# A change to a kernel

A Trainium2 kernel in raw Bass. Each change is traced through the code before it is run; then its result is given, and at the end why.

## The inputs

From the reference program:

~~~python
D_MODEL = 1024
BATCH = 1
SEQ = 256
DEPTH = 1
HEAD_DIM_A = 64
N_HEADS_A = 8
WIDTH_A = N_HEADS_A * HEAD_DIM_A
DILATED_BRANCHES = ((128, 1), (512, 4), (2048, 16))
N_HEADS_B = 8
QK_NOPE_DIM = 64
QK_ROPE_DIM = 32
V_HEAD_DIM = 64
QK_HEAD_DIM_B = QK_NOPE_DIM + QK_ROPE_DIM
Q_LORA_RANK = 768
KV_LORA_RANK = 256
WIDTH_B = N_HEADS_B * V_HEAD_DIM
ROPE_THETA = 10000.0
MIX_WIDTH = WIDTH_A + WIDTH_B
D_FF = 4 * D_MODEL
REL_BUCKETS = 32
REL_MAX_DIST = 2048
Q_BLOCK = 128
EPS = 1e-6
IN_SPLITS = (WIDTH_A, WIDTH_A, WIDTH_A, Q_LORA_RANK, KV_LORA_RANK, QK_ROPE_DIM)
IN_WIDTH = sum(IN_SPLITS)
DEPTH_2 = 2
PLE_DIM = 256
N_HEADS = 16
HEAD_DIM = 64
ATT_DIM = N_HEADS * HEAD_DIM
NSA_KV_HEADS = 4
NSA_KV_DIM = NSA_KV_HEADS * HEAD_DIM
CMP_BLOCK = 32
CMP_STRIDE = 16
CMP_HIDDEN = 256
SEL_BLOCK = 64
SEL_TOPN = 16
WINDOW = 512
NSA_Q_BLOCK = 64
NSA_PROJ = ATT_DIM + 6 * NSA_KV_DIM + 3 * N_HEADS
MOBA_KV_HEADS = 4
MOBA_KV_DIM = MOBA_KV_HEADS * HEAD_DIM
MOBA_BLOCK = 256
def setup_inputs(seed=0):
    out = dict(first_inputs(seed))
    for name, value in second_inputs(seed + 1).items():
        if name != "x":
            out[name + "_2"] = value
    return out
def setup_inputs(seed=0):
    import zlib
    import numpy as np
    out = dict(_drawn_inputs(seed))
    spreads = {}
    factors = {'qnorm_a_g': 4.199,
     'knorm_a_g': 4.011,
     'cq_norm_g': 5.852,
     'ckv_norm_g': 3.437,
     'qnorm_b_g': 3.586,
     'knorm_b_g': 3.232,
     'ln_ple_2': 5.016,
     'a_q_norm_2': 6.274,
     'a_k_norm_2': 4.851,
     'a_ck_pos_2': 7.173,
     'kv_norm_2': 3.31,
     'k_norm_shared_2': 5.31,
     'b_q_norm_2': 5.324,
     'moe_b_group_2': 6.15,
     'moe_b_expert_2': 3.996}
    for name, (base, spread) in spreads.items():
        noise = np.random.default_rng([zlib.crc32(name.encode()), seed]).standard_normal(out[name].shape)
        drawn = base * np.exp(spread * noise) if base else spread * noise
        out[name] = jnp.asarray(drawn.astype(out[name].dtype))
    for name, factor in factors.items():
        out[name] = (out[name] * factor).astype(out[name].dtype)
    return out
~~~

## The kernel

This version passes the check below. Parts that the changes do not touch are left out, as marked.

~~~python
import math
import numpy as np
TOKENS, TILES, P = 256, 2, 128
D_MODEL, KB = 1024, 8
HEADS_A, DIM_A = 8, 64
Q_RANK, KV_RANK, NOPE, ROPE = 768, 256, 64, 32
DIM_B = NOPE + ROPE
IN_WIDTH = 3 * HEADS_A * DIM_A + Q_RANK + KV_RANK + ROPE
NSA_WIDTH = 1024 + 6 * 256 + 48
HEADS, KV_HEADS, DIM = 16, 4, 64
N_CMP, CMP_PAD = 15, 16
EXPERTS, GROUPS, PER_GROUP = 32, 4, 8
# ... lines 13 to 16 left out
UNITS, RAW, UNIT = 32, 3, 3072
# ... lines 18 to 34 left out
def route_table():
    t = np.zeros((P, ROUTE_WIDTH), np.float32)
    def put(name, value, rows=P):
        at, width = ROUTE[name]
        t[:rows, at:at + width] = value
# ... lines 40 to 57 left out
def constant_table():
    t = np.zeros((P, TABLE_WIDTH), np.float32)
    def put(name, value, rows=P):
        at, width = TABLE[name]
        t[:rows, at:at + width] = value.reshape(rows, width)
# ... lines 63 to 90 left out
def build_program(nc, a, out):
# ... lines 92 to 110 left out
    rows = sb("rows", [P, TILES, D_MODEL])
# ... lines 112 to 120 left out
    stat = sb("stat", [P, 1400])
# ... lines 122 to 127 left out
    parts = nc.alloc_sbuf_tensor_at("parts", [P, 2, 2, UNIT], F32R, offset=region + RAW * UNIT * 4)
# ... lines 129 to 184 left out
    rope_tmp = rows[:, 1, 0:512].rearrange("p (x h d) -> p x h d", x=4, h=8)
# ... lines 186 to 222 left out
    x_split, x_high_made = sem("x_split"), sem("x_high_made")
    in_high, in_split, down_high, down_split = (sem(n) for n in ("in_high", "in_split", "down_high", "down_split"))
    cleared = sem("cleared")
    squares_summed, roots_taken, rooted = (sem(n) for n in ("squares_summed", "roots_taken", "rooted"))
# ... lines 227 to 229 left out
    dve_step, pool_step, mix_step = sem("dve_step"), sem("pool_step"), sem("mix_step")
# ... lines 231 to 250 left out
    logits_made, shifted, exped, cw_ready = (sem(n) for n in ("logits_made", "shifted", "exped", "cw_ready"))
# ... lines 252 to 295 left out
        layer = len(unit_at) - 1
# ... lines 297 to 312 left out
    def linear(w, k, n_cols, operand, dest, kind, norm=None, norm_part=0):
# ... lines 314 to 319 left out
        for width in wide:
            group = []
            for t in range(TILES):
                engine = "dve" if kind == "add" or (kind == "copy" and t == 1) else "act"
                took[engine] += 1
                group.append(dict(m=len(lins), width=width, t=t, operand=operand, dest=dest[:, t, c0:c0 + width],
                                  kind=kind, engine=engine, took=took[engine],
                                  scale=norm and norm["parts"][norm_part][3]["scale"][:, t:t + 1],
                                  rooted=norm and norm["rooted"] + norm_part + 1))
# ... lines 329 to 375 left out
    def root(n, dim, n_part=P):
# ... lines 377 to 379 left out
        roots.append(dict(m=len(roots), sum=v[0], root=v[1], mean=v[2], tmp=v[3], first=v[4], scale=v[5], dim=dim))
# ... lines 381 to 383 left out
    def scales(r, lo, n):
        return r["scale"].rearrange("p (t h) -> p t h", t=TILES)[:, :, lo:lo + n]
    norms = []
    def norm(sources):
        n = dict(m=len(norms), parts=[(s, d, w, root(TILES, w)) for s, d, w in sources],
                 sums=sum(len(x["parts"]) for x in norms) * TILES,
                 rooted=sum(len(x["parts"]) for x in norms))
        norms.append(n)
        return n
    n_mix = norm([(h, rows, D_MODEL)])
# ... lines 394 to 396 left out
    n_lat = norm([(proj[:, :, 1536:2304], rows[:, :, 0:Q_RANK], Q_RANK),
                  (proj[:, :, 2304:2560], rows[:, :, Q_RANK:Q_RANK + KV_RANK], KV_RANK)])
# ... lines 399 to 414 left out
    n_ffn = norm([(h, rows, D_MODEL)])
    t_ffn = turn(h, KB, [(x_high, gains["norm_ffn_g"], x_low)])
    units()
    n_nsa = norm([(h, rows, D_MODEL)])
# ... lines 419 to 433 left out
    n_moe, t_moe = [None, None], [None, None]
    n_ple, t_ple, t_embed, l_embed, l_gate = ([None, None] for _ in range(5))
    def moe_and_ple(layer):
        n_moe[layer] = norm([(h, rows, D_MODEL)])
# ... lines 438 to 441 left out
        n_ple[layer] = norm([(h, rows, D_MODEL)])
# ... lines 443 to 446 left out
    n_moba = norm([(h, rows, D_MODEL)])
# ... lines 448 to 467 left out
    def core(heads_here, at, gate=None, add=False):
# ... lines 469 to 511 left out
    def act_norm(act, n):
        for i, (src, dest, width, r) in enumerate(n["parts"]):
# ... lines 514 to 518 left out
    def act_root(act, r):
        nc.scalar.activation(r["root"], r["sum"], ACT.Sqrt, scale=1.0 / r["dim"],
# ... lines 521 to 526 left out
    def dve_root(dve, r, signal=None):
# ... lines 528 to 533 left out
        last = nc.vector.tensor_tensor(r["scale"], r["first"], r["tmp"], ALU.mult)
# ... lines 535 to 538 left out
    def dve_norm(dve, n):
        for i, (src, dest, _, r) in enumerate(n["parts"]):
            dve_root(dve, r, rooted)
# ... lines 542 to 553 left out
    def take_turn(eng, jobs, engine):
        for j in jobs:
# ... lines 556 to 562 left out
            if "heads" in j:
# ... lines 564 to 566 left out
                if engine == "act":
                    last = nc.scalar.copy(to, src) if gain is None else nc.scalar.activation(to, src, ACT.Copy,
                                                                                             scale=gain)
# ... lines 570 to 574 left out
            for d in j["dests"]:
                dest, gain = d[0], d[1]
                if gain is None:
# ... lines 578 to 581 left out
                    elif split:
                        last = nc.vector.tensor_tensor(d[2][:, j["j"]:j["j"] + 2, :], src, to, ALU.subtract)
# ... lines 584 to 586 left out
                for kk in range(2):
                    k = j["j"] + kk
                    src = bank[:, b, kk * 256:kk * 256 + 256]
                    if engine == "act":
                        last = nc.scalar.activation(dest[:, k, :], src, ACT.Copy, scale=gain[:, k:k + 1])
                    elif split:
                        last = nc.vector.scalar_tensor_tensor(out=d[2][:, k, :], in0=src, scalar=gain[:, k:k + 1],
                                                              in1=dest[:, k, :], op0=ALU.mult, op1=ALU.subtract)
# ... lines 595 to 619 left out
    def split(eng, number, engine):
# ... lines 621 to 631 left out
        else:
            eng.wait_ge(weights_high, number + 1)
            nc.vector.tensor_tensor(low, raw_weights, high, ALU.subtract).then_inc(weights_split, 1)
# ... lines 635 to 638 left out
    def take_linear(eng, jobs, engine):
        for group in zip(jobs[0::2], jobs[1::2]):
# ... lines 641 to 643 left out
            for j in group:
# ... lines 645 to 647 left out
                if j["rooted"]:
                    eng.wait_ge(rooted, j["rooted"])
# ... lines 650 to 652 left out
                elif j["kind"] == "gate":
                    nc.scalar.activation(j["dest"], src, ACT.Sigmoid, scale=j["scale"]).then_inc(act_took, 1)
                elif j["rooted"] and engine == "act":
                    nc.scalar.activation(j["dest"], src, ACT.Copy, scale=j["scale"]).then_inc(act_took, 1)
                elif j["rooted"]:
                    nc.vector.tensor_scalar(j["dest"], src, j["scale"], None, ALU.mult).then_inc(dve_took, 1)
# ... lines 659 to 667 left out
    def scale_heads(engine, view, scale, signal):
        n, d = view.shape[2], view.shape[3]
        for t in range(TILES):
            last = engine.tensor_tensor(view[:, t], view[:, t], scale[:, t].unsqueeze(2).to_broadcast([P, n, d]),
# ... lines 672 to 708 left out
    def dve_latent_sums(dve):
# ... lines 710 to 714 left out
        dve_link(dve, nc.vector.tensor_reduce(r_bk["sum"], rows[:, 0, :].rearrange("p (h d) -> p h d", d=64), AX.X,
# ... lines 716 to 832 left out
    def dve_shift_compressed(dve):
# ... lines 834 to 836 left out
        nc.vector.tensor_tensor(rows_, rows_, c_share[:, :].unsqueeze(2).to_broadcast([P, TILES * HEADS, CMP_PAD]),
                                ALU.subtract).then_inc(c_shifted, 1)
# ... lines 839 to 926 left out
    def pe_in(pe, u, i=0):
# ... lines 928 to 931 left out
        for k in range(KB):
            for n, (w, x) in enumerate(((HIGH, x_high), (HIGH, x_low), (LOW, x_high))):
                mm = nc.tensor.matmul(bank[:, b, 0:256], parts[:, u % 2, w, k * P:(k + 1) * P], x[:, k, :],
                                      start=k == 0 and n == 0, stop=k == KB - 1 and n == 2)
        mm.then_inc(hid_made, 1)
    def pe_down(pe, u, i=0):
        pe.wait_ge(down_split, OPEN + u + 1 + i * BODY)
        pe.wait_ge(hid_ready, u + 1 + i * BODY)
        for t in range(TILES):
            for x, w in ((HIGH, HIGH), (HIGH, LOW), (LOW, HIGH)):
                for half in range(2):
                    mm = nc.tensor.matmul(bank[:, 2 * t + half, :], hid_parts[:, u % 2, x, t * P:(t + 1) * P],
                                          parts[:, u % 2, w, 2048 + half * 512:2048 + (half + 1) * 512],
                                          start=False, stop=False, skip_group_check=True)
        mm.then_inc(down_made, 1)
    def pe_units(pe):
        with pe.Fori(0, ROUNDS) as i:
            for u in range(BODY):
                pe_in(pe, u + 1, i)
                pe_down(pe, u, i)
        for u in range(ROUNDS * BODY, UNITS):
            if u + 1 < UNITS:
                pe_in(pe, u + 1)
            pe_down(pe, u)
    def bent_rows(u):
        return junk[:, 256 + (u % 2) * 256:512 + (u % 2) * 256]
    def act_high_in(act, u, i=0):
        act.wait_ge(in_landed[u % RAW], in_landed_at(u) + i * (BODY // RAW * 16))
        nc.scalar.copy(parts[:, u % 2, HIGH, 0:1024], raw[:, u % RAW, 0:1024]).then_inc(in_high, 1)
    def act_high_down(act, u, i=0):
        act.wait_ge(down_landed[u % RAW], down_landed_at(u) + i * (BODY // RAW * 16))
        act.wait_ge(down_made, OPEN + u - 1 + i * BODY)
        nc.scalar.copy(parts[:, u % 2, HIGH, 2048:3072], raw[:, u % RAW, 2048:3072]).then_inc(down_high, 1)
    def act_first_units(act):
        act_high_in(act, 0)
        act_high_down(act, 0)
        act_high_in(act, 1)
    def act_units(act):
        def step(u, i=0, last=UNITS):
            act.wait_ge(hid_made, u + 1 + i * BODY)
            nc.scalar.activation(bent_rows(u), bank[:, 4 + u % 2, 0:256], ACT.Relu).then_inc(bent, 1)
            if u + 2 < last:
                act_high_in(act, u + 2, i)
            if u + 1 < last:
                act_high_down(act, u + 1, i)
        with act.Fori(0, ROUNDS) as i:
            for u in range(BODY):
                step(u, i)
        for u in range(ROUNDS * BODY, UNITS):
            step(u)
    def dve_low_in(dve, u, i=0):
        dve.wait_ge(in_high, u + 1 + i * BODY)
        nc.vector.tensor_tensor(parts[:, u % 2, LOW, 0:1024], raw[:, u % RAW, 0:1024], parts[:, u % 2, HIGH, 0:1024],
                                ALU.subtract).then_inc(in_split, 1)
    def dve_low_down(dve, u, i=0):
        dve.wait_ge(down_high, u + 1 + i * BODY)
        nc.vector.tensor_tensor(parts[:, u % 2, LOW, 2048:3072], raw[:, u % RAW, 2048:3072],
                                parts[:, u % 2, HIGH, 2048:3072], ALU.subtract).then_inc(down_split, 1)
    def dve_units(dve):
        def step(u, i=0):
            dve.wait_ge(bent, u + 1 + i * BODY)
            rows_here = bent_rows(u)
            nc.vector.tensor_tensor(rows_here, rows_here, rows_here, ALU.mult).then_inc(hid_scaled, 1)
            dve.wait_ge(hid_scaled, u + 1 + i * BODY)
            dve.wait_ge(down_made, OPEN + u - 1 + i * BODY)
            nc.vector.tensor_copy(hid_parts[:, u % 2, HIGH, :], rows_here).then_inc(hid_high, 1)
            dve.wait_ge(hid_high, u + 1 + i * BODY)
            nc.vector.tensor_tensor(hid_parts[:, u % 2, LOW, :], rows_here, hid_parts[:, u % 2, HIGH, :],
                                    ALU.subtract).then_inc(hid_ready, 1)
            if u + 2 < UNITS:
                dve_low_in(dve, u + 2, i)
            if u + 1 < UNITS:
                dve_low_down(dve, u + 1, i)
        with dve.Fori(0, ROUNDS) as i:
            for u in range(BODY):
                step(u, i)
        for u in range(ROUNDS * BODY, UNITS):
            step(u)
        r = n_ffn["parts"][0][3]
        dve.wait_ge(rooted, n_ffn["rooted"] + 1)
        dve_link(dve, nc.vector.tensor_tensor(r["mean"], r["scale"], r["scale"], ALU.mult))
        scale = r["mean"]
        dve.wait_ge(down_made, OPEN + UNITS)
        for t in range(TILES):
            for half in range(2):
                cols = h[:, t, half * 512:(half + 1) * 512]
                nc.vector.scalar_tensor_tensor(out=cols, in0=bank[:, 2 * t + half, :], scalar=scale[:, t:t + 1],
                                               in1=cols, op0=ALU.mult, op1=ALU.add).then_inc(units_added, 1)
    def wait_units_added(eng, s):
        eng.wait_ge(units_added, 4 * (s + 1))
    def pool_clear_acc(pool, layer):
        wait_took(pool, l_nsa_o if layer == 0 else l_moba_o)
        nc.gpsimd.memset(acc, 0.0).then_inc(acc_zeroed, 1)
# ... lines 1025 to 1044 stand in the diff
    def pe_route(pe, layer):
        for t in range(TILES):
            for k in range(KB):
                mm = nc.tensor.matmul(bank[:, 0, t * 64:t * 64 + 36], turned_x[:, k, t * P:(t + 1) * P],
                                      route_w[:, layer, k, :], start=k == 0, stop=k == KB - 1)
        mm.then_inc(logits_made, 1)
    def pe_places(pe, layer):
        pe.wait_ge(chosen_made, layer + 1)
        for t in range(TILES):
            mm = nc.tensor.matmul(bank[0:EXPERTS, 1, 0:2], chosen[:, t, :], table_of("ones")[:, 0:2], start=t == 0,
                                  stop=t == 1)
        mm.then_inc(counted, 1)
        nc.tensor.matmul(bank[:, 2, 0:64], table_of("before"), chosen[:, :, :].rearrange("p t e -> p (t e)"), start=True,
                         stop=False, skip_group_check=True)
        nc.tensor.matmul(bank[:, 2, 32:64], table_of("ones"), chosen[:, 0, :], start=False, stop=False,
                         skip_group_check=True)
        pe.wait_ge(counts_ready, layer + 1)
        nc.tensor.matmul(bank[:, 2, 0:64], counts[:, :], table_of("first", EXPERTS), start=False, stop=True,
                         skip_group_check=True)
        nc.tensor.matmul(bank[:, 2, 64:128], counts[:, :], table_of("bounds", EXPERTS), start=True, stop=True,
                         skip_group_check=True).then_inc(slots_made, 1)
    def pe_gather(pe, layer):
        pe.wait_ge(x_split, TILES * (layer + 1))
        pe.wait_ge(place_made, layer + 1)
        for k in range(KB):
            if k >= 4:
                pe.wait_ge(sorted_ready, KB * layer + k - 3)
            for t in range(TILES):
                for x in (high_rows, low_rows):
                    mm = nc.tensor.matmul(bank[:, 4 + k % 4, :], x[:, t, k, :], place[:, t, :],
                                          start=t == 0 and x is high_rows, stop=t == 1 and x is low_rows)
            mm.then_inc(gathered, 1)
    def pe_shares(pe, layer):
        pe.wait_ge(cw_ready, layer + 1)
        for q in range(SORT_TILES):
            for t in range(TILES):
                mm = nc.tensor.matmul(bank[:, 3, q * EXPERTS:(q + 1) * EXPERTS],
                                      place[:, t, q * P:(q + 1) * P].bitcast(F32), cw[:, t, :], start=t == 0,
                                      stop=t == 1)
        mm.then_inc(shares_made, 1)
    def pe_flip_places(pe, layer):
        for q in range(SORT_TILES):
            for t in range(TILES):
                mm = nc.tensor.transpose(bank[:, q // 2, (q % 2) * 256 + t * P:(q % 2) * 256 + (t + 1) * P],
                                         place[:, t, q * P:(q + 1) * P].bitcast(F32), ident)
        mm.then_inc(place_flipped, 1)
    def act_sort(act, layer):
        for k in range(KB):
            act.wait_ge(gathered, KB * layer + k + 1)
            nc.scalar.activation(sorted_x[:, k, :], bank[:, 4 + k % 4, :], ACT.Copy,
                                 scale=gains[f"ln_ffn{layer}"][:, k:k + 1]).then_inc(sorted_ready, 1)
        act.wait_ge(sorted_ready, KB * (layer + 1))
    def act_block_x(act, layer, b):
        if b < EXPERTS:
            at = act.value_load(steps_i[0:1, b:b + 1], min_val=0, max_val=SORT_TILES - 1) * P
        else:
            at = (b - EXPERTS + 1) * P
        nc.scalar.copy(block_x[:, b % 2], sorted_x[:, :, ds(at, P)]).then_inc(ex_copied, 1)
    def act_experts(act, layer):
        first = BLOCKS * layer
        act.wait_ge(steps_ready, layer + 1)
        act_block_x(act, layer, 0)
        act_block_x(act, layer, 1)
        act.wait_ge(place_flipped, layer + 1)
        for half in range(2):
            nc.scalar.copy(place_turned[:, 2 * half:2 * half + 2, :].rearrange("p q n -> p (q n)"),
                           bank[:, half, :]).then_inc(place_kept, 1)
        for b in range(BLOCKS):
            act.wait_ge(ex_up, first + b + 1)
            nc.scalar.activation(silus[:, b % 2, :], bank[:, 4 + b % 2, 0:P], ACT.Silu).then_inc(ex_silu, 1)
            if b + 2 < BLOCKS:
                act_block_x(act, layer, b + 2)
            act.wait_ge(ex_turned, first + b + 1)
            nc.scalar.copy(hidTs[:, b % 2, :], bank[:, 6 + b % 2, 0:P]).then_inc(ex_kept, 1)
        for q in range(SORT_TILES):
            if q == 0:
                act.wait_ge(ex_added, first + BLOCKS)
            nc.scalar.copy(acc_high[:, q, :], acc[:, q * D_MODEL:(q + 1) * D_MODEL]).then_inc(acc_rounded, 1)
    def pe_experts(pe, layer):
        first = BLOCKS * layer
# ... lines 1125 to 1173 left out
    def dve_experts(dve, layer):
# ... lines 1175 to 1200 left out
        for q in range(SORT_TILES):
            dve.wait_ge(acc_rounded, SORT_TILES * layer + q + 1)
            v.tensor_tensor(acc_low[:, q, :], acc[:, q * D_MODEL:(q + 1) * D_MODEL], acc_high[:, q, :],
                            ALU.subtract).then_inc(acc_split, 1)
# ... lines 1205 to 1215 left out
    def dve_route(dve, layer):
# ... lines 1217 to 1223 left out
        scale = n_moe[layer]["parts"][0][3]["scale"]
        dve.wait_ge(logits_made, layer + 1)
        for t in range(TILES):
            link(v.scalar_tensor_tensor(out=rt[:, t, 0:36], in0=bank[:, 0, t * 64:t * 64 + 36], scalar=scale[:, t:t + 1],
                                        in1=route_b[:, layer, :], op0=ALU.mult, op1=ALU.add))
        link(v.tensor_reduce(c1(36), rt[:, :, 0:4], AX.X, ALU.max))
        v.tensor_tensor(rt[:, :, 40:44], rt[:, :, 0:4], wide(c1(36), 4), ALU.subtract).then_inc(shifted, 1)
# ... lines 1231 to 1249 left out
        v.tensor_tensor(rt[:, :, 48:56], rt[:, :, 88:96], wide(c1(46), 8), ALU.subtract).then_inc(shifted, 1)
# ... lines 1251 to 1268 left out
        link(v.tensor_tensor(picks[:, 1], chosen[:, :, :], picks[:, 0], ALU.subtract))
# ... lines 1270 to 1278 left out
                                 [P, 2, TILES, EXPERTS]), ALU.mult))
        link(v.tensor_reduce(slot_of[:, :, :], product, AX.X, ALU.add))
        for t in range(TILES):
            last = v.tensor_scalar(place[:, t, :], table_of("place"), slot_of[:, 0, t:t + 1], None, ALU.is_equal)
        link(last)
        for t in range(TILES):
            last = v.scalar_tensor_tensor(out=place[:, t, :], in0=table_of("place"), scalar=slot_of[:, 1, t:t + 1],
                                          in1=place[:, t, :], op0=ALU.is_equal, op1=ALU.add)
        last.then_inc(place_made, 1)
        link(v.tensor_copy(bounds[:, :, :].rearrange("p a e -> p (a e)"), bank[:, 2, 64:128]))
        starts, ends = bounds[:, 0, :], bounds[:, 1, :]
        link(v.tensor_scalar(home[:, :], starts, 128.0, None, ALU.is_ge))
        for edge in (256.0, 384.0):
            link(v.scalar_tensor_tensor(out=home[:, :], in0=starts, scalar=edge, in1=home[:, :], op0=ALU.is_ge,
                                        op1=ALU.add))
        link(v.tensor_copy(steps_i[:, 0:EXPERTS], home[:, :]))
        def over(x, n):
            return x.unsqueeze(1).to_broadcast([P, n, EXPERTS])
        def along(name, n):
            return table_of(name).unsqueeze(2).to_broadcast([P, n, EXPERTS])
        in0, in1 = (scratch[:, i * 128:i * 128 + 96].rearrange("p (x e) -> p x e", x=EXTRA) for i in (0, 1))
        v.tensor_tensor(in0, over(starts, EXTRA), along("edge", EXTRA), ALU.is_lt)
        link(v.tensor_tensor(in1, over(ends, EXTRA), along("edge", EXTRA), ALU.is_gt))
        link(v.tensor_tensor(in0, in0, in1, ALU.mult))
        link(v.tensor_tensor(in0, in0, over(table_of("expert"), EXTRA), ALU.mult))
        link(v.tensor_reduce(strays[:, :], in0, AX.X, ALU.add))
        v.tensor_copy(steps_i[:, EXPERTS:EXPERTS + EXTRA], strays[:, :]).then_inc(steps_ready, 1)
        v.tensor_tensor(hot1, hot1, wide(c1(57), 8), ALU.mult)
        link(v.tensor_tensor(hot2, hot2, wide(c1(58), 8), ALU.mult))
        link(v.tensor_tensor(hot1, hot1, hot2, ALU.add))
        by_group(cw, hot1).then_inc(cw_ready, 1)
        in0, in1 = (scratch[:, 256 + i * 128:384 + i * 128].rearrange("p (q e) -> p q e", q=SORT_TILES) for i in (0, 1))
        v.tensor_tensor(in0, over(starts, SORT_TILES), along("slot", SORT_TILES), ALU.is_le)
        link(v.tensor_tensor(in1, over(ends, SORT_TILES), along("slot", SORT_TILES), ALU.is_gt))
        link(v.tensor_tensor(in0, in0, in1, ALU.mult))
        dve.wait_ge(shares_made, layer + 1)
        link(v.tensor_tensor(in0, in0, bank[:, 3, 0:128].rearrange("p (q e) -> p q e", q=SORT_TILES), ALU.mult))
        link(v.tensor_tensor(in1, over(home[:, :], SORT_TILES), along("tile", SORT_TILES), ALU.is_equal))
        link(v.tensor_tensor(in1, in1, in0, ALU.mult))
        link(v.tensor_reduce(home_w[:, :], in1.rearrange("p q e -> p e q"), AX.X, ALU.add))
        in1 = scratch[:, 0:96].rearrange("p (x e) -> p x e", x=EXTRA)
        link(v.tensor_tensor(in1, over(home[:, :], EXTRA), along("extra", EXTRA), ALU.is_lt))
        link(v.tensor_tensor(in1, in1, in0[:, 1:SORT_TILES, :], ALU.mult))
        v.tensor_reduce(extra_w[:, :], in1, AX.X, ALU.add).then_inc(masks_ready, 1)
        dve.wait_ge(masks_ready, layer + 1)
    def pe_moe_and_ple(pe, layer):
        wait_took(pe, l_nsa_o if layer == 0 else l_moba_o)
        pe_turn(pe, t_moe[layer])
        wait_turned(pe, t_moe[layer])
        pe_route(pe, layer)
        pe_places(pe, layer)
        pe_gather(pe, layer)
        pe_shares(pe, layer)
        pe_flip_places(pe, layer)
        pe.wait_ge(sorted_ready, KB * (layer + 1))
        pe_experts(pe, layer)
        pe_combine(pe, layer)
        pe_turn(pe, t_embed[layer])
        wait_units_added(pe, layer + 1)
        pe_turn(pe, t_ple[layer])
        wait_turned(pe, t_embed[layer])
        pe_linear(pe, l_embed[layer])
        wait_turned(pe, t_ple[layer])
        pe_linear(pe, l_gate[layer])
    def act_moe_and_ple(act, layer):
        take_turn(act, t_moe[layer], "act")
        act_norm(act, n_moe[layer])
        act_split_rows(act, layer)
        act_route(act, layer)
        act_sort(act, layer)
        act_experts(act, layer)
        split_first(act, l_embed[layer], "act", 0, 2)
        take_turn(act, t_embed[layer], "act")
        split_first(act, l_embed[layer], "act", 2)
        take_turn(act, t_ple[layer], "act")
        take_linear(act, l_embed[layer], "act")
        wait_units_added(act, layer + 1)
        act_norm(act, n_ple[layer])
        take_linear(act, l_gate[layer], "act")
        act.wait_ge(ple_done, 4 * (layer + 1))
# ... lines 1359 to 1365 stand in the diff
        split_first(dve, l_embed[layer], "dve", 0, 2)
        take_turn(dve, t_ple[layer], "dve")
        split_first(dve, l_embed[layer], "dve", 2)
        take_linear(dve, l_embed[layer], "dve")
        wait_units_added(dve, layer + 1)
        dve_norm(dve, n_ple[layer])
        wait_took(dve, l_embed[layer])
        for g in range(2):
            take_linear(dve, l_gate[layer][2 * g:2 * g + 2], "dve")
            cols = slice(g * 512, (g + 1) * 512)
            for t in range(TILES):
                wait_took(dve, l_gate[layer][2 * g + t:2 * g + t + 1])
                nc.vector.tensor_tensor(ple_tmp[:, t, cols], ple_gate[:, t, cols], ple_y[:, t, cols],
                                        ALU.mult).then_inc(gated, 1)
                dve.wait_ge(gated, 4 * layer + 2 * g + t + 1)
                nc.vector.tensor_tensor(h[:, t, cols], h[:, t, cols], ple_tmp[:, t, cols], ALU.add).then_inc(ple_done, 1)
        dve.wait_ge(ple_done, 4 * (layer + 1))
    block = ctx.enter_context(nc.Block())
    def sp_chunk(sp, n):
        c = chunks[n]
        for wait in c["waits"]:
            sp.wait_ge(*wait)
        sp.dma_start(c["view"], c["src"]).then_inc(c["landed"][0], 16)
    @block.sync
    def _(sp):
        for t in range(TILES):
            sp.dma_start(h[:, t, :], a["x"][0, t * P:(t + 1) * P, :]).then_inc(x_loaded, 16)
        for n in range(unit_at[0]):
            sp_chunk(sp, n)
        sp_units(sp)
        for n in range(unit_at[0], unit_at[1]):
            sp_chunk(sp, n)
        sp_experts(sp, 0)
        for n in range(unit_at[1], unit_at[2]):
            sp_chunk(sp, n)
        sp_experts(sp, 1)
        for n in range(unit_at[2], len(chunks)):
            sp_chunk(sp, n)
        for t in range(TILES):
            sp.wait_ge(ple_done, 7 + t)
            sp.dma_start(out[0, t * P:(t + 1) * P, :], h[:, t, :]).then_inc(stored, 16)
        sp.wait_ge(stored, 32)
    @block.gpsimd
    def _(pool):
        steps = [0]
        def link(ins):
            steps[0] += 1
            ins.then_inc(pool_step, 1)
            pool.wait_ge(pool_step, steps[0])
        g = nc.gpsimd
        g.memset(zeros[:, :], 0.0)
        g.memset(kcT[:, 64:], 0.0)
        g.memset(eps[:, :], EPS).then_inc(cleared, 1)
        for dest, src in small:
            pool.dma_start(dest, src, allow_slow_non_contiguous=True).then_inc(small_loaded, 16)
        pool.wait_ge(bias_row_ready, 1)
        pool.dma_start(toep_dram.rearrange("(h p n) -> h p n", h=HEADS_A, p=P),
                       bias_row[:, :].unsqueeze(1).to_broadcast([HEADS_A, P, SPAN])).then_inc(toep_spread, 16)
        pool.wait_ge(toep_spread, 16)
        pool.dma_start(toep[:, :, P:SPAN], bass.AP(toep_dram.tensor, 127, [[SPAN - 1, P], [P * SPAN, HEADS_A], [1, 256]])
                       ).then_inc(toep_ready, 16)
        pool.dma_start(toep[:, :, 0:P], bass.AP(toep_dram.tensor, 255, [[SPAN - 1, P], [P * SPAN, HEADS_A], [1, P]])
                       ).then_inc(toep_ready, 16)
        wait_took(pool, l_ukv)
        pool.wait_ge(squared, 4)
        pool.wait_ge(sums_ready, 1)
        pool.wait_ge(sines_ready, 2)
        wait_small(pool)
        q4, k4, kv4 = heads(qb, 8, 96), heads(kb, 8, 96), heads(kvb, 8, 128)
        sine, cosine = rope[:, 6], rope[:, 7]
        for t in range(TILES):
            g.tensor_tensor(k4[:, t, :, 0:NOPE], kv4[:, t, :, 0:NOPE],
                            gain_bk[:, 0:NOPE].unsqueeze(1).to_broadcast([P, 8, NOPE]), ALU.mult)
            g.tensor_tensor(rope_k[:, t, :], proj[:, t, 2560:2592], gain_bk[:, NOPE:DIM_B], ALU.mult)
            link(g.tensor_tensor(q4[:, t], q4[:, t], gain_bq[:, :].unsqueeze(1).to_broadcast([P, 8, DIM_B]), ALU.mult))
            for x1, x2, n in ((q4[:, t, :, NOPE:NOPE + 16], q4[:, t, :, NOPE + 16:DIM_B], 8),
                              (rope_k[:, t, 0:16].unsqueeze(1), rope_k[:, t, 16:32].unsqueeze(1), 1)):
                cos = cosine[:, t].unsqueeze(1).to_broadcast([P, n, 16])
                sin = sine[:, t].unsqueeze(1).to_broadcast([P, n, 16])
                tmp = rope_tmp[:, :, 0:n, :]
                g.tensor_tensor(tmp[:, 0], x1, cos, ALU.mult)
                g.tensor_tensor(tmp[:, 1], x2, sin, ALU.mult)
                g.tensor_tensor(tmp[:, 2], x2, cos, ALU.mult)
                link(g.tensor_tensor(tmp[:, 3], x1, sin, ALU.mult))
                g.tensor_tensor(x1, tmp[:, 0], tmp[:, 1], ALU.subtract)
                link(g.tensor_tensor(x2, tmp[:, 2], tmp[:, 3], ALU.add))
            link(g.tensor_copy(k4[:, t, :, NOPE:DIM_B], rope_k[:, t].unsqueeze(1).to_broadcast([P, 8, ROPE])))
        pool.wait_ge(scale_ready, 3)
        scale_heads(g, heads(qb, 8, 96), scales(r_bq, 0, 8), pool_scaled)
        scale_heads(g, heads(kb, 8, 96), scales(r_bk, 0, 8), pool_scaled)
        wait_took(pool, l_nsa[:6])
        g.memset(blocks[0], 0.0)
        g.memset(blocks[1], 0.0).then_inc(blocks_cleared, 1)
        for i in range(2):
            for t in range(TILES):
                src = proj[:, t, 1024 + 256 * i:1280 + 256 * i].rearrange("p (g d) -> p g d", d=64)
                last = g.tensor_copy(rows[:, i, t * 512:(t + 1) * 512].rearrange("p (g x d) -> p g x d", g=4, x=2),
                                     src.unsqueeze(2).to_broadcast([P, 4, 2, 64]))
            last.then_inc(doubled, 1)
        pool.wait_ge(scale_ready, 5)
# ... lines 1466 to 1474 stand in the diff
        pe.wait_ge(cleared, 1)
        wait_table(pe)
        pe.wait_ge(x_loaded, 32)
        pe_turn(pe, t_mix)
        wait_turned(pe, t_mix)
        pe_linear(pe, l_in[:4])
        wait_small(pe)
        nc.tensor.matmul(bank[0:HEADS_A, 4, 0:SPAN], rel[:, :], const("onehot", 32), start=True,
                         stop=True).then_inc(bias_row_made, 1)
        for i in range(2):
            mm = nc.tensor.transpose(bank[:, 5, i * 16:(i + 1) * 16], pos_rows[:, i, :], ident[0:16, 0:16])
        mm.then_inc(pos_turned, 1)
        pe_linear(pe, l_in[4:])
        pe.wait_ge(bias_row_ready, 1)
        pe.wait_ge(pos_ready, 1)
        wait_took(pe, l_in)
        pe_turn(pe, t_cq)
        pe_turn(pe, t_ckv)
        wait_turned(pe, t_cq + t_ckv)
        pe_linear(pe, l_uq)
        pe_linear(pe, l_ukv)
        pe.wait_ge(dve_scaled, 2)
        pe_turn(pe, t_a)
        wait_turned(pe, t_a)
        wait_took(pe, l_ukv)
        pe_attention(pe, att_a)
        pe.wait_ge(pool_scaled, 2)
        pe.wait_ge(probT_ready, att_b["first"])
        pe.wait_ge(mixed, att_b["first"] // 4)
        pe_turn(pe, t_b)
        wait_turned(pe, t_b)
        pe_attention(pe, att_b)
        pe.wait_ge(mixed, att_n["first"] // 4)
        pe_turn(pe, t_mix1)
        wait_turned(pe, t_mix1)
        pe_linear(pe, l_o)
        wait_took(pe, l_o)
        pe_turn(pe, t_ffn)
        pe_clear(pe, 0)
        wait_turned(pe, t_ffn)
        pe_in(pe, 0)
        pe_units(pe)
        wait_units_added(pe, 0)
        pe_turn(pe, t_nsa)
        wait_turned(pe, t_nsa)
        pe_linear(pe, l_nsa)
        wait_took(pe, l_nsa)
        for i in range(2):
            pe.wait_ge(doubled, i + 1)
            for gr in range(4):
                for t in range(TILES):
                    mm = nc.tensor.transpose(
                        bank[:, 2 * i + gr // 2, (gr % 2) * 256 + t * P:(gr % 2) * 256 + (t + 1) * P],
                        rows[:, i, t * 512 + gr * P:t * 512 + (gr + 1) * P], ident)
            mm.then_inc(cmp_turned, 1)
        pe.wait_ge(dve_scaled, 3)
        pe_turn(pe, t_nq)
        for i in range(2):
            w1 = cmp_chunks[i]["view"]
            pe.wait_ge(*cmp_chunks[i]["landed"])
            pe.wait_ge(blocks_made, i + 1)
            for j in range(16):
                mm = nc.tensor.matmul(bank[0:64, 2 * i, 0:256], blocks[i][:, j, :, :].rearrange("p g n -> p (g n)"),
                                      w1[:, j, :], start=j == 0, stop=j == 15)
            mm.then_inc(cmp_hid_made, 1)
        pe.wait_ge(pool_scaled, 4)
        pe_turn(pe, t_nk)
        for i in range(2):
            pe.wait_ge(gelu_done, i + 1)
            for c in range(2):
                mm = nc.tensor.transpose(bank[:, 2 * i + 1, c * 64:(c + 1) * 64], hid_rows[:, i, c * P:(c + 1) * P],
                                         ident[0:64, 0:64])
            mm.then_inc(hid_turned, 1)
        for i in range(2):
            pe.wait_ge(hid_kept, i + 1)
            for gr in range(4):
                for c in range(2):
                    mm = nc.tensor.matmul(bank[0:CMP_PAD, 2 * i, gr * 64:(gr + 1) * 64],
                                          cmp_hid[:, i, c, gr * CMP_PAD:(gr + 1) * CMP_PAD], cmp_w2[:, i, c, :],
                                          start=c == 0, stop=c == 1)
# ... lines 1555 to 1595 left out
    def _(act):
# ... lines 1597 to 1620 left out
        for t in range(TILES):
            squares(rows[:, t], proj[:, t, 0:1024], last=t == 1)
# ... lines 1623 to 1630 left out
        for t in range(TILES):
            squares(rows[:, 0, t * 512:(t + 1) * 512].rearrange("p (h d) -> p h d", d=64),
# ... lines 1633 to 1699 left out
        for g in range(2):
# ... lines 1701 to 1703 left out
            for t in range(TILES):
                squares(rows[:, g, t * 512:(t + 1) * 512], moba_q[:, t, g * 512:(g + 1) * 512], last=t == 1)
# ... lines 1706 to 1719 left out
    def _(dve):
# ... lines 1721 to 1749 left out
        link(v.tensor_scalar(rope[:, 1], rope[:, 1], magic, None, ALU.subtract))
# ... lines 1751 to 1763 left out
        v.tensor_reduce(r_a["sum"], rows[:, :, :].rearrange("p t (h d) -> p (t h) d", d=64), AX.X,
# ... lines 1765 to 1830 left out
        v.tensor_tensor(cmp_kv[:, 0], cmp_kv[:, 0], r_kc["scale"].unsqueeze(2).to_broadcast([CMP_PAD, 4, 64]),
# ... lines 1832 to 1862 left out
        for g in range(2):
# ... lines 1864 to 1866 left out
            v.tensor_reduce(r_mq[g]["sum"], rows[:, g, :].rearrange("p (h d) -> p h d", d=64), AX.X,
# ... lines 1868 to 1908 left out
~~~

## The check

Each version is built for the chip and then run in the instruction-level simulator with its race detector on. The run must end, and the outputs must be finite and agree with the reference within bounds. A version can fail by a data race, a semaphore race, a deadlock, NaN or inf, wrong values, a read of memory that it has not written, or a refusal by the build. The simulator fills memory that was never written with NaN and refuses most reads of bytes that still belong to an earlier tile. The race detector takes semaphore waits and drains, with what follows from them, as order. Queue order serves between TensorE's matmuls and transposes, except in the row-tile case below; on another engine it does not order a compute instruction's write after an earlier compute instruction's read, whatever the distance. It also counts as data races, when nothing orders them, two engines on one PSUM bank and 32-partition quadrant, reads included; two matmuls from different row tiles of one tiling mode into one bank and quadrant; and two Pool instructions in which different Q7 cores both read or both write the same 16 partitions, the cores being counted from each operand's start partition. A wait on an engine's compute instruction covers its earlier compute instructions. Most reads of SBUF or PSUM bytes last written under another tensor's name are refused, padding included.

## Change 1, to the kernel above

~~~diff
--- before.py
+++ after.py
@@ -1025,20 +1025,19 @@
     def by_chunk(x, t):
         return x[:, t, :].rearrange("p (c k) -> p k c", k=KB)
     high_rows = x_high[:, :, :].rearrange("p k n -> p (k n)").rearrange("p (t k c) -> p t k c", t=TILES, k=KB)
+    full_rows = rows[:, :, :].rearrange("p t (k c) -> p t k c", k=KB)
     low_rows = x_low[:, :, :].rearrange("p k n -> p (k n)").rearrange("p (t k c) -> p t k c", t=TILES, k=KB)
     def act_split_rows(act, layer):
         r = n_moe[layer]["parts"][0][3]
         act.wait_ge(rooted, n_moe[layer]["rooted"] + 1)
         for t in range(TILES):
+            nc.scalar.activation(full_rows[:, t], by_chunk(h, t), ACT.Copy, scale=r["scale"][:, t:t + 1])
             nc.scalar.activation(high_rows[:, t], by_chunk(h, t), ACT.Copy,
                                  scale=r["scale"][:, t:t + 1]).then_inc(x_high_made, 1)
-    def dve_split_rows(dve, layer):
-        r = n_moe[layer]["parts"][0][3]
-        dve.wait_ge(rooted, n_moe[layer]["rooted"] + 1)
-        for t in range(TILES):
-            dve.wait_ge(x_high_made, TILES * layer + t + 1)
-            nc.vector.scalar_tensor_tensor(out=low_rows[:, t], in0=by_chunk(h, t), scalar=r["scale"][:, t:t + 1],
-                                           in1=high_rows[:, t], op0=ALU.mult, op1=ALU.subtract).then_inc(x_split, 1)
+    def pool_split_rows(pool, layer):
+        for t in range(TILES):
+            pool.wait_ge(x_high_made, TILES * layer + t + 1)
+            nc.gpsimd.tensor_tensor(low_rows[:, t], full_rows[:, t], high_rows[:, t], ALU.subtract).then_inc(x_split, 1)
     def table_of(name, n=P):
         at, width = ROUTE[name]
         return routes[0:n, at:at + width]
@@ -1359,7 +1358,6 @@
     def dve_moe_and_ple(dve, layer):
         take_turn(dve, t_moe[layer], "dve")
         dve_norm(dve, n_moe[layer])
-        dve_split_rows(dve, layer)
         dve_route(dve, layer)
         dve_experts(dve, layer)
         take_turn(dve, t_embed[layer], "dve")
@@ -1466,9 +1464,11 @@
         scale_heads(g, nks, scales(r_nk, 0, 4), pool_scaled)
         scale_heads(g, nkw, scales(r_nk, 4, 4), pool_scaled)
         pool_clear_acc(pool, 0)
+        pool_split_rows(pool, 0)
         pool.wait_ge(scale_ready, 6)
         scale_heads(g, mk, scales(r_mk, 0, 4), pool_scaled)
         pool_clear_acc(pool, 1)
+        pool_split_rows(pool, 1)
     @block.tensor
     def _(pe):
         pe.sem_inc(down_made, OPEN)
~~~

### Trace

1. The hunks, in the diff's order.
- New view `full_rows`: the `rows` tensor `[P, 2, 1024]` seen as `[p, t, k, c]`, so full_rows[:, t] is [128, 8, 128].
- `act_split_rows`: one added ScalarE activation per t, writing `h * scale` to `full_rows[:, t]` ahead of the write of `high_rows[:, t]`.
- `dve_split_rows` is deleted: a wait on `rooted`, two waits on `x_high_made`, two VectorE writes of `low_rows`, and two `x_split` increments.
- `pool_split_rows` is added: two waits on `x_high_made`, and two GpSimd subtractions from `full_rows` and `high_rows` into `low_rows`, each incrementing `x_split`.
- The call in `dve_moe_and_ple` is removed. Calls on Pool are added after each `pool_clear_acc`.
- No PSUM bank and no allocation changes.

2. Shapes and engine legality. `rows[:, t, :]` has 1024 columns, split as k=8, c=128. `by_chunk(h, t)` gives `p k c` with c=128 and k=8, and `high_rows[:, t]` is also [128, 8, 128]. Element (k, c) means the same token value in all three. All operands of the Pool subtraction are SBUF tensors starting at one partition, so the bar on GpSimd touching PSUM is not reached. Each Q7 core works on its own 16 partitions. The value is `h*scale - high`, formed in two instructions instead of one, with the same meaning.

3. Is the added write of `rows` ordered after earlier users? `act_norm(act, n_moe[layer])` runs just before, and `n_moe[layer] = norm([(h, rows, D_MODEL)])` makes `rows` the destination of its squares. `act_split_rows` then executes `act.wait_ge(rooted, n_moe[layer]["rooted"] + 1)`. That root is computed from the sums of those squares, so the wait on it follows the squares and covers ACT's earlier writes. Closed by the `rooted` wait, which ACT keeps.

4. Does Pool read complete data? For layer 0 the waits are `x_high_made` 1 and 2; for layer 1 they are 3 and 4. The increment sits on the high activation, which follows the full activation in ACT's program, and a wait on an engine's compute instruction covers its earlier compute instructions. Both operands are therefore written, under the names `rows` and `x_high`. Closed.

5. Is `low_rows` free when Pool writes it? `pool_clear_acc` begins with `wait_took(pool, l_nsa_o if layer == 0 else l_moba_o)`, and the split follows it on Pool. Once those linear results have been taken, their matmuls have finished, with the earlier TensorE reads before them. The readers afterwards are in `pe_gather`, behind `pe.wait_ge(x_split, TILES * (layer + 1))`, with values 2 and 4. Pool supplies exactly 2 increments per layer, and no other incrementer of `x_split` is visible. Closed for the printed readers.

6. When is `rows` next overwritten? The next printed writer in the block under the name `rows` is `act_norm(act, n_ple[layer])`. Pool's read completes with `x_split`; PE waits on that before the gather; ACT waits on `gathered` in `act_sort` long before `n_ple`. Closed through that chain.

7. Can Pool's new waits deadlock? Pool waits in layer 0 for ACT's two activations, which need `rooted` from `dve_norm`; that needs nothing from Pool's later program. The next Pool wait is `scale_ready` 6, for MoBA keys, which come after layer 0. The clear of `acc` stays ahead of each split. No cycle appears.

8. What went with the removed block on VectorE? The deleted function had `dve.wait_ge(rooted, n_moe[layer]["rooted"] + 1)`. In the new order `dve_norm(dve, n_moe[layer])` is followed directly by `dve_route(dve, layer)`. The norm calls `dve_root(dve, r, rooted)`, whose last instruction is `last = nc.vector.tensor_tensor(r["scale"], r["first"], r["tmp"], ALU.mult)`. The route then takes `scale = n_moe[layer]["parts"][0][3]["scale"]` and reads `scalar=scale[:, t:t + 1]` on the same engine. Which wait now stands between that write and that read?

9. The printed wait is `dve.wait_ge(logits_made, layer + 1)`. Does it imply `rooted`? On PE the sequence is `pe_turn(pe, t_moe[layer])`, `wait_turned`, `pe_route`, with `logits_made` incremented on the last route matmul. `pe_route` reads `turned_x` and `route_w`, not the scale, and has no wait on `rooted`. The scale is applied afterwards by VectorE, which is why PE need not wait for it. The first point where PE depends on the root is `x_split` in `pe_gather`, after `pe_route` and `pe_places`. `pe_places` itself waits for `chosen_made`, produced by this same route. So `logits_made` does not carry the order.

10. Does `dve_root` or `dve_norm` close with its own wait? Lines 535 to 538, 542 to 553 and 1217 to 1223 are left out. The printed users point one way: `dve_units` executes `dve.wait_ge(rooted, n_ffn["rooted"] + 1)` before reading `r["scale"]` on VectorE, and `take_linear` executes `eng.wait_ge(rooted, j["rooted"])` for either engine. Each consumer, VectorE included, carries the wait itself. In the previous version the split carried it for the route. On the printed lines no wait remains.

11. Does VectorE's in-order queue suffice? The Trainium skill's Vector engine page states that the drain between operations does not make a same-engine read-after-write safe, and names precisely a `[P,1]` statistic used as the next operation's per-partition scalar, read stale on trn2. Here the scale is `[P, 1]` per t, written by the last instruction of the norm and read as the scalar of the first route instruction printed. The detector takes waits and drains as order, so the pair is unordered. `link` on the first route instruction comes after its read, so it is too late for t=0. For t=1 the link on the t=0 instruction happens to cover the earlier write, so the exposed read is `scale[:, 0:1]`.

12. The fault is met in layer 0, t=0, before any expert work, and does not depend on timing: the detector sees no edge on any schedule. The new Pool path closes through `x_high_made` and `x_split`. The forecast is a data race on the MoE norm's `scale` between VectorE's root and its route, unless an unprinted line waits for `rooted`.

Verdict before the run: it fails with a data race (chance of passing: 12 in 100).

### Result

The version failed with a data race.

~~~text
RaceCondition: Single-core race (core 0)
READ(stat) without proper synchronization with prior op WRITE(stat) which is DVE instruction #641, but this READ is only synchronized with DVE instructions through #640.
Prior Instruction I-9552 : DVE TensorTensor wait:S[dve_step]>=81 out=[dt.float32@stat_set+766:[[1400, 128], [1, 2]]] in=[dt.float32@stat_set+764:[[1400, 128], [1, 2]], dt.float32@stat_set+762:[[1400, 128], [1, 2]]] op=AluOpType.mult  update:S[rooted]++1
Current Instruction I-9554 : DVE TensorScalarPtr wait:S[logits_made]>=1 out=[dt.float32@rt_set:[[512, 128], [1, 36]]] in=[dt.float32@bank_set:[[4096, 128], [1, 36]], dt.float32@stat_set+766:[[1400, 128], [1, 1]], dt.float32@route_b_set:[[72, 128], [1, 36]]] op0=AluOpType.mult reverse0=False op1=AluOpType.add reverse1=False apply_transpose=False is_tensor_scalar_addr=False is_scalar_tensor_tensor=True is_tensor_tensor_scan=False negate_second_output=False  update:S[dve_step]++1
~~~

## Why change 1 failed

Another version passed the same check. Against the failing version:

~~~diff
--- before.py
+++ after.py
@@ -1358,6 +1358,7 @@
     def dve_moe_and_ple(dve, layer):
         take_turn(dve, t_moe[layer], "dve")
         dve_norm(dve, n_moe[layer])
+        dve.wait_ge(rooted, n_moe[layer]["rooted"] + 1)
         dve_route(dve, layer)
         dve_experts(dve, layer)
         take_turn(dve, t_embed[layer], "dve")
~~~

The removed `dve_split_rows` held more than the subtraction. Its `dve.wait_ge(rooted, n_moe[layer]["rooted"] + 1)` was what ordered VectorE's own root before `dve_route` in the passing kernel.

After the change `dve_norm` ends with the multiply into `r["scale"]` (I-9552, incrementing `rooted`). `dve_route` then waits only on `logits_made` and reads `scalar=scale[:, t:t + 1]` (I-9554). The message shows the write at `stat_set+766`, two columns wide, and the read of one column at the same offset, so this is t=0. The write is DVE instruction #641, and the read is synchronized only through #640. `logits_made` cannot supply the edge: `pe_route` reads `turned_x` and `route_w` and never waits for the scale.

The rule comes from the message and the Trainium skill's Vector engine page: a same-engine read after write needs a semaphore or the like. The repair's added wait on `rooted` before `dve_route` restores the edge and cures the fault.

A chip can be harmed too: that page measured a `[P,1]` statistic read stale as the next operation's scalar, which is this pattern if `logits_made` is already met and no other VectorE operation stands between (lines 1217 to 1223 are left out). This kernel was not run on a chip.

The trace in hindsight. The forecast was right. Step 8 decided it by listing the wait deleted along with the split; steps 9 and 11 closed the alternatives, `logits_made` and queue order, and step 11 named the exact read, `scale[:, 0:1]`, which the message confirms.

Step 9 is false in "The first point where PE depends on the root is `x_split`": `pe_places` comes earlier and waits on `chosen_made`, which the route produces from the scale. Its conclusion about `logits_made` stands.

Step 10 rested on left-out lines; the message settles that none of them waits for this root. The passing version keeps the Pool split, so the closures of steps 2 to 7 hold for the check.

To carry over. When a block is moved to another engine, list each semaphore wait it held and find which later instructions on the old engine relied on it, including reads of that engine's own results, such as a `[P, 1]` scale.
